# A change to a kernel

A Trainium2 kernel in raw Bass. Each change is traced through the code before it is run; then its result is given, and at the end why.

## The inputs

From the reference program:

~~~python
D_MODEL = 1024
BATCH = 1
SEQ = 512
DEPTH = 1
CHUNK = 64
N_META = 16
Q_BLOCK = 128
EPS = 1e-6
ROPE_THETA = 10000.0
CONV_W = 256
CONV_K = 3
MLA_HEADS = 8
QK_NOPE = 64
QK_ROPE = 32
QK_HEAD = QK_NOPE + QK_ROPE
V_HEAD = 64
MLA_W = MLA_HEADS * V_HEAD
Q_RANK = 256
KV_RANK = 128
RET_HEADS = 4
RET_HEAD = 64
RET_W = RET_HEADS * RET_HEAD
D_MIX = CONV_W + MLA_W + RET_W
IN_SPLITS = (CONV_W, CONV_W, CONV_W, CONV_W, Q_RANK, KV_RANK, QK_ROPE, MLA_W, RET_W, RET_W, RET_W, RET_W)
D_IN = int(np.sum(IN_SPLITS))
IN_OFFSETS = tuple(int(o) for o in np.cumsum(IN_SPLITS)[:-1])
MEM_LEN = 256
GLA_HEADS = 4
GLA_DK = D_MODEL // 8
GLA_DV = D_MODEL // 4
GLA_GATE_RANK = 16
GLA_GATE_TEMP = 16.0
GLA_CHUNK = 64
DSA_HEADS = 8
DSA_KV_HEADS = 2
DSA_HEAD_DIM = 128
IDX_HEADS = 8
IDX_DIM = 64
IDX_TOPK_MAX = 256
MEM_HEADS = 4
MEM_HEAD_DIM = D_MODEL // 4
N_GROUPS = 4
EXPERTS_PER_GROUP = 4
N_EXPERTS = N_GROUPS * EXPERTS_PER_GROUP
EXPERT_TOPK = 2
D_EXPERT = D_MODEL // 4
def setup_inputs(seed=0):
    out = dict(first_inputs(seed))
    for name, value in second_inputs(seed + 1).items():
        if name != "x":
            out[name + "_2"] = value
    return out
def setup_inputs(seed=0):
    import zlib
    import numpy as np
    out = dict(_drawn_inputs(seed))
    spreads = {}
    factors = {'conv_b': 3.946,
     'q_a_norm': 5.877,
     'kv_a_norm': 3.555,
     'q_norm': 8.0,
     'k_norm': 4.273,
     'g_mem_2': 6.32,
     'gla_norm_2': 31.957,
     'dsa_q_norm_2': 28.918,
     'dsa_k_norm_2': 26.239,
     'idx_k_norm_2': 14.692,
     'mem_q_norm_2': 8.0,
     'mem_k_norm_2': 7.805,
     'b_r1_2': 61.921,
     'b_r2_2': 56.877,
     'b_gla_a2_2': 3.387,
     'g_ffn_2': 8.0}
    for name, (base, spread) in spreads.items():
        noise = np.random.default_rng([zlib.crc32(name.encode()), seed]).standard_normal(out[name].shape)
        drawn = base * np.exp(spread * noise) if base else spread * noise
        out[name] = jnp.asarray(drawn.astype(out[name].dtype))
    for name, factor in factors.items():
        out[name] = (out[name] * factor).astype(out[name].dtype)
    return out
~~~

## The kernel

This version passes the check below. Parts that the changes do not touch are left out, as marked.

~~~python
from contextlib import ExitStack
import numpy as np
import concourse.bass as bass
from concourse import mybir
F32 = mybir.dt.float32
F32R = mybir.dt.float32r
ALU = mybir.AluOpType
ACTF = mybir.ActivationFunctionType
X = mybir.AxisListType.X
P = 128
D = 1024
KC = D // P
SEQ = 512
NT = SEQ // P
# ... lines 15 to 29 left out
D_EXP = 256
# ... lines 31 to 33 left out
SPLIT_SLOTS = 4
UNIT = 1024
# ... lines 36 to 60 left out
    def after(self, *key):
        section, value = self.known.get(key, (self.section, 1)) if not self.ends else self.known[key]
        return self.sems[section], value
    def end_of(self, section):
        return self.sems[section], self.ends.get(section, 1)
def weight_items(w):
    items = {}
    def add(name, src, cols, chunks=KC, per=2):
# ... lines 69 to 116 left out
    items["router"] = [(list(range(KC)), 20, [
        (0, 4, w["w_r1_2"][0].rearrange("(k p) n -> p k n", p=P)),
        (4, 20, w["w_r2_2"][0].rearrange("(k p) n -> p k n", p=P))])]
    for e in range(N_EXP):
        units = []
        for k0 in range(0, KC, 2):
# ... lines 123 to 127 left out
    for e in range(N_EXP):
        for n in range(2):
            add(f"down{e}{n}", w["w_down_2"][0, e], [(512 * n, 512 * n + 512)], chunks=2)
    return items
E_UNITS = 6
E_SLOTS = 12
def make_order():
    order = [("constants",), ("norm", "h")]
# ... lines 136 to 150 left out
            order += [("mla_transposes", j // NT)]
        if j < n:
            order += [("mla_scores", j)]
    order += pieces
    order += [("ret_norm",), ("mix_one",), ("item", "w_out0"), ("item", "w_out1"), ("barrier", "gla")]
    order += [("norm", "h2")]
    order += [("item", n) for n in ("small2", "gla_q", "gla_k")]
    order += [("gla_low",), ("gla_decays", 0), ("item", "gla_v0"), ("gla_decays", 1), ("item", "gla_v1")]
    for h in range(GLA_H):
        order += [("gla_states", h), ("gla_values", h)]
        if h + 2 < GLA_H:
            order += [("gla_decays", h + 2)]
        if h == 1:
            order += [("gla_rstd", 0), ("item", "gla_g0")]
    order += [("gla_rstd", 1), ("item", "gla_g1"), ("item", "gate00"), ("mix", "gla")]
    order += [("item", n) for n in ("w_o00", "gate01", "w_o01")]
    order += [("barrier", "dsa"), ("idx_key",), ("item", "idx_q")]
    order += [("idx_scores", t) for t in range(1, NT)]
    order += [("item", "dsa_kv"), ("item", "dsa_q0"), ("dsa_prepare", "k"), ("item", "dsa_q1"), ("dsa_prepare", "q0")]
    order += [("dsa_prepare", "q1"), ("barrier", "dsa2")]
    n = NT * DSA_H
    for j in range(n + 3):
        order += [("dsa_values", j - 3)] * (j >= 3) + [("dsa_turn", j - 2)] * (2 <= j < n + 2) + [("dsa_scores", j)] * (j < n)
    order += [("item", n) for n in ("gate10", "w_o10", "gate11", "w_o11")]
    order += [("barrier", "mem"), ("norm", "mem")]
    order += [("item", n) for n in ("mem_kv0", "mem_kv1", "mem_kv2", "mem_kv3", "mem_q0")]
    order += [("mem_prepare", "k"), ("item", "mem_q1"), ("mem_prepare", "q0"), ("mem_prepare", "q1"), ("barrier", "mem2")]
    n = NT * MEM_H
    for j in range(n + 3):
        order += [("mem_values", j - 3)] * (j >= 3) + [("mem_turn", j - 2)] * (2 <= j < n + 2) + [("mem_scores", j)] * (j < n)
    order += [("item", n) for n in ("gate20", "w_o20", "gate21", "w_o21")]
    order += [("mix", "merged"), ("item", "w_out20"), ("item", "w_out21")]
    order += [("barrier", "experts"), ("norm", "ffn"), ("split_x",), ("item", "router"), ("weights", 4), ("route",)]
    order += [("sort",), ("resort",), ("weights", E_UNITS)]
# ... lines 185 to 192 stand in the diff
        if 2 <= v < n + 2:
# ... lines 194 to 199 stand in the diff
    return ["start"] + [step[1] for step in order if step[0] == "barrier"]
NORMS = {"h": "ln_w", "h2": "g_mix_2", "ffn": "g_ffn_2", "mem": "g_mem_2"}
def program(nc, w, out, known):
    order = make_order()
    items = weight_items(w)
    units, first_unit = [], {}
    for step in order:
        if step[0] == "item":
            first_unit[step[1]] = len(units)
            units += items[step[1]]
    expert_unit = len(units)
    for e in range(N_EXP):
        units += items[f"expert{e}"] + items[f"down{e}0"] + items[f"down{e}1"]
    with ExitStack() as ctx:
        base = 16512
        def sb(name, shape, at_kb, dt=F32):
            assert base + at_kb * 1024 + 4 * int(np.prod(shape[1:])) <= nc.sbuf_usable_end, name
            return nc.alloc_sbuf_tensor_at(name, shape, dt, offset=base + round(at_kb * 32) * 32)
        def semaphore(name):
            return ctx.enter_context(nc.semaphore(name))
        ps = ctx.enter_context(nc.psum_tensor("ps", [P, 8, 512], F32))
        psf = ps[:, :, :].rearrange("p b n -> p (b n)")
        raw = sb("raw", [P, RAW_SLOTS, UNIT], 0)
        w_hi = sb("w_hi", [P, SPLIT_SLOTS, UNIT], 16, F32R)
        w_lo = sb("w_lo", [P, SPLIT_SLOTS, UNIT], 32, F32R)
        act_hi = sb("act_hi", [P, KC, L], 48, F32R)
        act_lo = sb("act_lo", [P, KC, L], 64.5, F32R)
        mix_hi = sb("mix_hi", [P, KC, SEQ], 81, F32R)
        mix_lo = sb("mix_lo", [P, KC, SEQ], 97, F32R)
        x1 = sb("x1", [P, NT, D], 113)
        gains = sb("gains", [P, 64], 129)
        ident = sb("ident", [P, P], 129.25)
        gla_mask = sb("gla_mask", [P, P], 129.75)
        dsa_mask = sb("dsa_mask", [P, P], 130.25)
        mask_q = sb("mask_q", [1, P], 130.75)
        mask_k = sb("mask_k", [1, CHUNK], 131.25)
        ones = sb("ones", [P, 2], 131.5)
# ... lines 237 to 243 left out
        meta_t = sb("meta_t", [P, KC, N_META], 106)
# ... lines 245 to 332 left out
        mem_hi = sb("mem_hi", [P, KC, MEM], SC + 41.5, F32R)
        mem_lo = sb("mem_lo", [P, KC, MEM], SC + 49.5, F32R)
# ... lines 335 to 341 left out
        hid = sb("hid", [P, 3, D_EXP], SC + 48)
        e_silu = sb("e_silu", [P, 2, D_EXP], SC + 51)
        hid_hi = sb("hid_hi", [P, 2, D_EXP], SC + 53, F32R)
        hid_lo = sb("hid_lo", [P, 2, D_EXP], SC + 55, F32R)
# ... lines 346 to 383 left out
        PE = Progress(nc, ctx, "tensor", sections, known)
        ACT = Progress(nc, ctx, "scalar", sections, known)
        DVE = Progress(nc, ctx, "vector", sections, known)
        POOL = Progress(nc, ctx, "gpsimd", sections, known)
# ... lines 388 to 393 left out
        def barrier(eng, section):
            before = sections[sections.index(section) - 1]
            for other in (PE, ACT, DVE, POOL):
# ... lines 397 to 410 left out
        def split_slot(g):
            if g < expert_unit:
                return w_hi[:, g % SPLIT_SLOTS, :], w_lo[:, g % SPLIT_SLOTS, :]
            i = (g - expert_unit) % E_SLOTS
            if i < 8:
                hi, lo = (w_hi, w_lo) if i < 4 else (more_hi, more_lo)
# ... lines 417 to 421 left out
        def slot_free(g):
# ... lines 423 to 427 left out
            return ("unit", expert_unit - 1) if i < 8 else ("resorted", KC - 1)
# ... lines 429 to 438 left out
        def ITEM_NEEDS(name):
            if name in ("conv_a", "conv_b", "latent", "k_rope", "mla_z", "ret_qk", "ret_vz"):
                return [(DVE, ("lo", "h", KC - 1)), (DVE, ("meta_lo", "h"))]
# ... lines 442 to 445 left out
            if name in ("w_out0", "w_out1"):
                return [(DVE, ("conv_lo", 1)), (DVE, ("mix_lo", KC - 1))]
            if name.startswith(("small2", "gla", "gate", "idx", "dsa", "mem_q")):
                return [(DVE, ("lo", "h2", KC - 1))]
            if name.startswith("mem_kv"):
                return [(DVE, ("lo", "mem", KC - 1))]
            if name.startswith("w_o0"):
                return [(DVE, ("mix_lo", "gla", KC - 1))]
            if name.startswith("w_o1"):
                return [(DVE, ("mix_lo", "dsa", KC - 1))]
            if name.startswith("w_out2"):
                return [(DVE, ("mix_lo", "merged", KC - 1))]
            if name.startswith("w_o2"):
                return [(DVE, ("mix_lo", "mem", KC - 1))]
            if name == "router":
                return [(DVE, ("lo", "ffn", KC - 1))]
# ... lines 462 to 513 left out
        def _(sp):
# ... lines 515 to 517 left out
            sp.dma_start(ident[:, :], w["c_ident"]).then_inc(const_in, 16)
# ... lines 519 to 525 left out
            for g, (chunks, n, pieces) in enumerate(units):
                if g >= RAW_SLOTS:
                    sp.wait_ge(*POOL.after("w_lo", g - RAW_SLOTS))
# ... lines 529 to 536 left out
        def _(pool):
            pool.memset(g_rows[:, :], 0.0).then_inc(zeroed, 1)
            pool.memset(ones[:, :], 1.0).then_inc(zeroed, 1)
# ... lines 540 to 552 left out
            def split_low(upto):
                for g in range(fill[0], upto):
# ... lines 555 to 558 left out
                    pool.tensor_tensor(lo[:, 0:a], raw[:, g % RAW_SLOTS, 0:a], hi[:, 0:a].bitcast(F32),
                                       ALU.subtract).then_inc(*POOL.done(("w_lo", g)))
                fill[0] = max(fill[0], upto)
            def mla_norm_keys(t):
# ... lines 563 to 566 left out
                pool.tensor_tensor(x3, x3, ss[0:rows, 4, at:at + 8].unsqueeze(2).to_broadcast([rows, MLA_H, QKH]),
                                   ALU.mult).then_inc(*POOL.done(("hn1", "k", t)))
                pool.wait_ge(*POOL.after("hn1", "k", t))
                pool.tensor_tensor(x3, x3, qk_gain[0:rows, 1, :].unsqueeze(1).to_broadcast([rows, MLA_H, QKH]),
                                   ALU.mult).then_inc(*POOL.done(("hn2", "k", t)))
            for step, *a in order:
                if step == "mla_norm":
                    mla_norm_keys(a[0])
                elif step == "barrier":
                    barrier(pool, a[0])
                    POOL.section = a[0]
                    if a[0] == "experts":
                        pool.memset(all_ones[:, :], 1.0).then_inc(*POOL.done(("all_ones",)))
                elif step == "item":
                    split_low(min(expert_unit, first_unit[a[0]] + len(items[a[0]]) + 2))
                elif step == "weights":
                    split_low(min(len(units), expert_unit + a[0]))
                elif step == "split_x":
                    for t in range(NT):
                        pool.wait_ge(*ACT.after("xs_hi", t))
                        pool.tensor_tensor(xs_lo[:, t, :], xs[:, t, :], xs_hi[:, t, :].bitcast(F32),
                                           ALU.subtract).then_inc(*POOL.done(("xs_lo", t)))
        n_gain_dmas = len(GAINS) + 2
        @block.tensor
        def _(pe):
            readers = {b: [] for b in range(8)}
            def claim(bank, *who):
                for engine, key in readers[bank]:
                    pe.wait_ge(*engine.after(*key))
                readers[bank] = list(who)
            def product(dst, l_hi, l_lo, r_hi, r_lo, start, stop, skip=False):
                pe.matmul(dst, l_hi, r_hi, start=start, stop=False, skip_group_check=skip)
                pe.matmul(dst, l_hi, r_lo, start=False, stop=False, skip_group_check=skip)
                return pe.matmul(dst, l_lo, r_hi, start=False, stop=stop, skip_group_check=skip)
            def item(name):
                its = items[name]
                g0 = first_unit[name]
# ... lines 604 to 621 left out
                for u, (chunks, n, _) in enumerate(its):
                    g = g0 + u
                    pe.wait_ge(*POOL.after("w_lo", g))
                    wh = w_hi[:, g % SPLIT_SLOTS, 0:len(chunks) * n].rearrange("p (k n) -> p k n", n=n)
                    wl = w_lo[:, g % SPLIT_SLOTS, 0:len(chunks) * n].rearrange("p (k n) -> p k n", n=n)
                    n_all = n_acc + meta_row
                    for b in range(n_all):
# ... lines 629 to 631 left out
                        for j, k in enumerate(chunks):
# ... lines 633 to 638 left out
                            else:
                                rows = slice(off + P * b, off + P * b + P) if b < NT else slice(0, P)
                                dst = ps[:, bank, n * b:n * b + n] if small else ps[:, bank, 0:n]
                                mm = product(dst, a_hi[:, k, rows], a_lo[:, k, rows], wh[:, j, :], wl[:, j, :],
                                             first, last, skip=small)
# ... lines 644 to 648 left out
                    for b in range(meta_blocks):
                        if u == 0 and b == 0:
                            claim(4, *item_readers(name, "meta"))
                        for j, k in enumerate(chunks):
                            at = P * (b + (2 if name == "latent" else 0))
                            cols = slice(at, at + P)
                            mm = product(ps[:, 4, N_META * b:N_META * (b + 1)], wh[:, j, cols], wl[:, j, cols],
                                         a_hi[:, k, 0:N_META], a_lo[:, k, 0:N_META],
                                         u == 0 and j == 0 and b == 0, u == last_u and j == len(chunks) - 1, skip=True)
                    if meta_blocks:
                        mm.then_inc(*PE.done(("unit", g), *([("acc", name, "meta")] if u == last_u else [])))
            def norm(name):
                tiles = NORM_TILES[name]
                full = [t for t in tiles if t[2] == P]
                for k in range(KC):
                    bank = 4 + k % 4
                    claim(bank, (DVE, ("lo", name, k)))
                    for i, (_, scaled, _) in enumerate(full):
                        pe.wait_ge(*DVE.after("scaled", name, i))
                        tr = pe.transpose(ps[:, bank, P * i:P * i + P], scaled[:, P * k:P * k + P], ident[:, :])
                    tr.then_inc(*PE.done(("T", name, k)))
                if len(full) < len(tiles):
                    claim(3, (DVE, ("meta_t", name)))
                    pe.wait_ge(*DVE.after("scaled", name, len(full)))
                    for k in range(KC):
                        tr = pe.transpose(ps[:, 3, N_META * k:N_META * (k + 1)], tiles[-1][1][:, P * k:P * k + P],
                                          ident[0:N_META, 0:N_META])
                    tr.then_inc(*PE.done(("T", name, "meta")))
            def attention_transposes(tag, h, width, q_bank, k_bank, q_src, k_src):
                claim(q_bank, (ACT, ("qT", tag, h)))
                for t in range(NT):
                    tr = pe.transpose(ps[0:width, q_bank, P * t:P * t + P], q_src(t), ident[:, :])
                tr.then_inc(*PE.done(("qT", tag, h)))
                claim(k_bank, (DVE, ("kT", tag, h)))
                claim(k_bank + 1, (DVE, ("kT", tag, h)))
                pe.transpose(ps[0:width, k_bank, SEQ - N_META:SEQ], k_src(NT)[0:N_META, :], ident[0:N_META, 0:N_META])
                for t in range(NT):
                    tr = pe.transpose(ps[0:width, k_bank + 1, P * t:P * t + P], k_src(t), ident[:, :])
                tr.then_inc(*PE.done(("kT", tag, h)))
# ... lines 688 to 700 left out
            def mla_turn(j):
# ... lines 702 to 704 left out
                pe.transpose(ps[0:N_META, 7, 0:P], prob[:, j % 3, 0:N_META], ident[:, :]).then_inc(*PE.done(("PTm", "mla", j)))
                claim(6, (ACT, ("PT", "mla", j)))
                for b in range(t + 1):
                    tr = pe.transpose(ps[:, 6, P * b:P * b + P], prob[:, j % 3, N_META + P * b:N_META + P * (b + 1)], ident[:, :])
                tr.then_inc(*PE.done(("PT", "mla", j)))
# ... lines 710 to 745 left out
            def gla_low():
                pe.wait_ge(*ACT.after("sm2"))
                claim(6, (ACT, ("low_t",)))
                for t in range(NT):
                    tr = pe.transpose(ps[0:16, 6, P * t:P * t + P], sm2[:, t, 0:16], ident[:, :])
                tr.then_inc(*PE.done(("low_t",)))
# ... lines 752 to 758 left out
            def gla_states(h):
# ... lines 760 to 766 left out
                for t in range(NT):
                    tr = pe.transpose(ps[:, 6, P * t:P * t + P], g_ke[:, s, P * t:P * t + P], ident[:, :])
                tr.then_inc(*PE.done(("g_keT", h)))
# ... lines 770 to 804 left out
            def mix(tag):
                for c in range(KC):
                    bank = 4 + c % 4
                    claim(bank, (DVE, ("mix_lo", tag, c)))
                    for t in range(NT):
                        pe.wait_ge(*MIX_NEEDS(tag, c, t))
                        src = go if tag == "gla" else merged
                        tr = pe.transpose(ps[:, bank, P * t:P * t + P], src[:, t, P * c:P * c + P], ident[:, :])
                    tr.then_inc(*PE.done(("mixT", tag, c)))
            def idx_key():
                claim(6, (ACT, ("ikT",)))
                for t in range(NT):
                    pe.wait_ge(*DVE.after("ik2", t))
                    tr = pe.transpose(ps[:, 6, P * t:P * t + P], ik2[:, t, :], ident[:, :])
                tr.then_inc(*PE.done(("ikT",)))
# ... lines 820 to 829 left out
            def head_transposes(tag, c, src, last_needed):
                bank = 4 + c % 4
                claim(bank, (ACT, (tag, c)))
                for t in range(len(src)):
                    pe.wait_ge(*DVE.after(*last_needed[t]))
                    tr = pe.transpose(ps[:, bank, P * t:P * t + P], src[t], ident[:, :])
                tr.then_inc(*PE.done((tag, c)))
# ... lines 837 to 852 left out
            def dsa_turn(j):
# ... lines 854 to 856 left out
                for b in range(j % NT + 1):
                    tr = pe.transpose(ps[:, bank, P * b:P * b + P], d_prob[:, j % 3, P * b:P * b + P], ident[:, :])
                tr.then_inc(*PE.done(("d_PT", j)))
# ... lines 860 to 870 left out
            def mem_prepare(part):
                if part == "k":
                    for c in range(KC):
# ... lines 874 to 886 left out
            def mem_turn(j):
                pe.wait_ge(*DVE.after("m_norm", j))
                claim(6, (ACT, ("m_PT", j)))
                for b in range(2):
                    tr = pe.transpose(ps[:, 6, P * b:P * b + P], m_prob[:, j % 3, P * b:P * b + P], ident[:, :])
                tr.then_inc(*PE.done(("m_PT", j)))
# ... lines 893 to 896 left out
                    bank = MEM_BANKS[2 * h + c]
                    if t == 0:
                        claim(bank, (DVE, ("mix_lo", "mem", 2 * h + c)))
                    for b in range(2):
                        mm = pe.matmul(ps[:, bank, P * t:P * t + P], mv[:, b, 2 * P * h + P * c:2 * P * h + P * (c + 1)],
                                       m_probT[:, j % 2, P * b:P * b + P], start=(b == 0), stop=(b == 1))
                mm.then_inc(*PE.done(("m_O", j)))
            def sort():
                pe.wait_ge(*DVE.after("hot"))
                pe.wait_ge(*POOL.after("all_ones"))
                pe.wait_ge(sort_in, 32)
                claim(6, (DVE, ("counts",)))
                pe.matmul(ps[:, 6, 0:16], before_t[:, :], rt[:, 3, :], start=True, stop=True, skip_group_check=True)
                pe.matmul(ps[:, 6, 16:32], all_ones[:, :], rt[:, 3, :], start=True, stop=True,
                          skip_group_check=True).then_inc(*PE.done(("counts",)))
                for t in range(NT):
                    pe.wait_ge(*DVE.after("perm", t))
                pe.wait_ge(*DVE.after("combine"))
                claim(7, (DVE, ("combine_s",)))
                for s in range(NT):
                    for t in range(NT):
                        mm = pe.matmul(ps[:, 7, N_EXP * s:N_EXP * (s + 1)], perm[:, t, P * s:P * s + P].bitcast(F32),
                                       combine[:, t, :], start=(t == 0), stop=(t == NT - 1), skip_group_check=True)
                mm.then_inc(*PE.done(("combine_s",)))
            def resort():
                for t in range(NT):
                    pe.wait_ge(*POOL.after("xs_lo", t))
                for k in range(KC):
                    bank = k % 4
                    claim(bank, (DVE, ("s_lo", k)))
                    for t in range(NT):
                        for i, x in enumerate((xs_hi, xs_lo)):
                            mm = pe.matmul(ps[:, bank, :], x[:, t, P * k:P * k + P], perm[:, t, :], start=(t + i == 0),
                                           stop=(t == NT - 1 and i == 1))
# ... lines 931 to 978 stand in the diff
                            mm = product(ps[:, b0 + n, :], hid_hi[:, v % 2, P * c:P * c + P], hid_lo[:, v % 2, P * c:P * c + P],
# ... lines 980 to 986 stand in the diff
                    claim(bank, (ACT, ("permT", s)))
                    for t in range(NT):
                        tr = pe.transpose(ps[:, bank, P * t:P * t + P], perm[:, t, P * s:P * s + P].bitcast(F32), ident[:, :])
                    tr.then_inc(*PE.done(("permT", s)))
                for t in range(NT):
                    for n in range(2):
                        bank = (2 + 2 * t + n) % 8
                        claim(bank, (DVE, ("x", LAST, t)))
                        for s in range(NT):
                            pe.wait_ge(*ACT.after("permT", s))
                            pe.wait_ge(*DVE.after("y_lo", s))
                            p = permT[:, s, P * t:P * t + P]
                            pe.matmul(ps[:, bank, :], p, y_hi[:, s, 512 * n:512 * n + 512], start=(s == 0), stop=False)
                            mm = pe.matmul(ps[:, bank, :], p, y_lo[:, s, 512 * n:512 * n + 512], start=False, stop=(s == NT - 1))
                        mm.then_inc(*PE.done(("unsorted", t, n)))
            def latent_sums():
                pe.wait_ge(zeroed, 2)
                pe.wait_ge(*ACT.after("latent_sq", "meta"))
                claim(6, (DVE, ("lat_v",)))
                for t in range(NT):
                    for c in range(2):
                        pe.matmul(ps[:, 6, t:t + 1], cq_sq[:, c, P * t:P * t + P], ones[:, 0:1], start=(c == 0), stop=(c == 1))
                for t in range(NT):
                    pe.matmul(ps[:, 6, NT + t:NT + t + 1], ckv_sq[:, N_META + P * t:N_META + P * (t + 1)], ones[:, 0:1],
                              start=True, stop=True)
                pe.matmul(ps[0:N_META, 6, 8:9], ckv_sq[:, 0:N_META], ones[:, 0:1], start=True,
                          stop=True).then_inc(*PE.done(("lat_ss",)))
            def mix_one():
                for c in range(6):
                    bank = 6 + c % 2
                    claim(bank, (DVE, ("mix_lo", 2 + c)))
                    for t in range(NT):
                        if c < 4:
                            src = y_mla[:, t, P * c:P * c + P]
# ... lines 1021 to 1023 left out
                        tr = pe.transpose(ps[:, bank, P * t:P * t + P], src, ident[:, :])
                    tr.then_inc(*PE.done(("mixT", 2 + c)))
            active = []
            pe.wait_ge(const_in, 80)
            for step, *a in order:
                if step == "constants":
                    pe.wait_ge(gains_in, 16 * n_gain_dmas)
                    claim(7, (DVE, ("gains",)))
                    pe.transpose(ps[:, 7, 0:64], g_rows[:, :], ident[0:64, 0:64]).then_inc(*PE.done(("gains",)))
# ... lines 1033 to 1053 left out
                    mix_one(*a)
                elif step == "gla_low":
                    gla_low(*a)
                elif step == "gla_decays":
                    gla_decays(*a)
                elif step == "gla_states":
                    gla_states(*a)
                elif step == "gla_values":
                    gla_values(*a)
                elif step == "mix":
                    mix(*a)
                elif step == "idx_key":
                    idx_key(*a)
                elif step == "idx_scores":
                    idx_scores(*a)
                elif step == "dsa_prepare":
                    dsa_prepare(*a)
                elif step == "dsa_scores":
                    dsa_scores(*a)
                elif step == "dsa_turn":
                    dsa_turn(*a)
                elif step == "dsa_values":
                    dsa_values(*a)
                elif step == "mem_prepare":
                    mem_prepare(*a)
                elif step == "mem_scores":
                    mem_scores(*a)
                elif step == "mem_turn":
                    mem_turn(*a)
                elif step == "mem_values":
                    mem_values(*a)
                elif step == "sort":
                    sort()
                elif step == "resort":
                    resort()
                    pe.wait_ge(*DVE.after("flags"))
                    active = [pe.value_load(flags[0:1, i:i + 1], min_val=0, max_val=1) for i in range(16)]
                elif step == "up":
                    up(*a)
                elif step == "turn":
                    turn(*a)
                elif step == "down":
                    down(*a)
                elif step == "unsort":
                    unsort()
                elif step == "barrier":
                    barrier(pe, a[0])
                    PE.section = a[0]
        @block.scalar
        def _(act):
            fill = [0]
            def split_high(upto):
                for g in range(fill[0], upto):
                    chunks, n, _ = units[g]
                    a = len(chunks) * n
                    act.wait_ge(w_landed[g % RAW_SLOTS], landed[g])
                    if slot_free(g):
                        act.wait_ge(*PE.after(*slot_free(g)))
                    nc.scalar.activation(split_slot(g)[0][:, 0:a], raw[:, g % RAW_SLOTS, 0:a], ACTF.Copy).then_inc(*ACT.done(("w_hi", g)))
                fill[0] = max(fill[0], upto)
            def rsqrt_start(key, v):
                act.wait_ge(*DVE.after("v", *key))
                nc.scalar.activation(v[1], v[0], ACTF.Ln).then_inc(*ACT.done(("ln", *key)))
                act.wait_ge(*ACT.after("ln", *key))
                nc.scalar.activation(v[1], v[1], ACTF.Exp, scale=-0.5).then_inc(*ACT.done(("y0", *key)))
            def norm(name):
                tiles = NORM_TILES[name]
                if name == "h":
                    act.wait_ge(x_in, 80)
                if name == "mem":
                    act.wait_ge(mem_landed, 32)
                act.wait_ge(*DVE.after("ss0", name))
                for i, (src, scaled, rows) in enumerate(tiles):
                    for key in NORM_NEEDS(name, i):
# ... lines 1128 to 1134 left out
                for k in range(KC):
# ... lines 1136 to 1236 left out
                    for t in range(NT):
                        act.wait_ge(*PE.after("acc", name, t))
                        i = NT * n + t
                        if i >= 2:
                            act.wait_ge(*DVE.after(tag + "q_ss", i - 2))
                        else:
                            act.wait_ge(*DVE.after(tag + "k_ss", 2 + i))
                        nc.scalar.activation(d_sq[:, i % 2, :], ps[:, t, :], ACTF.Square).then_inc(*ACT.done((tag + "q_sq", i)))
                        nc.scalar.activation(dq[:, t, 512 * n:512 * n + 512], ps[:, t, :],
                                             ACTF.Copy).then_inc(*ACT.done(("dq" if tag == "d" else "mq", n, t)))
                elif name == "dsa_kv":
                    for t in range(NT):
                        act.wait_ge(*PE.after("acc", name, t))
                        if t >= 2:
                            act.wait_ge(*DVE.after("dk_ss", t - 2))
                        nc.scalar.activation(d_sq[:, t % 2, 0:256], ps[:, t, 0:256], ACTF.Square).then_inc(*ACT.done(("dk_sq", t)))
                        nc.scalar.activation(dk[:, t, :], ps[:, t, 0:256], ACTF.Copy).then_inc(*ACT.done(("dk", t)))
                        nc.scalar.activation(dv[:, t, :], ps[:, t, 256:512], ACTF.Copy).then_inc(*ACT.done(("dv", t)))
                elif name.startswith("mem_kv"):
                    n = int(name[-1])
                    for t in range(2):
                        act.wait_ge(*PE.after("acc", name, t))
                        if n < 2:
                            if n:
                                act.wait_ge(*DVE.after("mk_ss", t))
                            nc.scalar.activation(d_sq[:, t, :], ps[:, t, :], ACTF.Square).then_inc(*ACT.done(("mk_sq", 2 * n + t)))
                        dst = (mk if n < 2 else mv)[:, t, 512 * (n % 2):512 * (n % 2) + 512]
                        nc.scalar.activation(dst, ps[:, t, :], ACTF.Copy).then_inc(*ACT.done(("mkv", n, t)))
            def resort():
                for k in range(KC):
                    act.wait_ge(*PE.after("resorted", k))
                    nc.scalar.activation(mix_hi[:, k, :], ps[:, k % 4, :], ACTF.Copy,
                                         scale=col("g_ffn_2", k)).then_inc(*ACT.done(("s_hi", k)))
            def up(v):
                act.wait_ge(*PE.after("up", v))
                if v >= 2:
                    act.wait_ge(*DVE.after("hid", v - 2))
                done = ACT.done(("e_silu", v))
                nc.scalar.activation(e_silu[:, v % 2, :], ps[:, v % 2, 0:D_EXP], ACTF.Silu).then_inc(*done)
            def turn(v):
                act.wait_ge(*PE.after("turn", v))
# ... lines 1278 to 1284 stand in the diff
                    nc.scalar.activation(permT[:, s, :], ps[:, s % 2, :], ACTF.Copy).then_inc(*ACT.done(("permT", s)))
                for s in range(NT):
                    act.wait_ge(*DVE.after("y", NT * (N_EXP - 1) + s))
                    nc.scalar.activation(y_hi[:, s, :], y_exp[:, s, :], ACTF.Copy).then_inc(*ACT.done(("y_hi", s)))
            def gla_low():
                act.wait_ge(*PE.after("low_t"))
                nc.scalar.activation(low_t[:, :], ps[0:16, 6, :], ACTF.Copy).then_inc(*ACT.done(("low_t",)))
            def gla_decays(h):
                s = h % 2
                act.wait_ge(*PE.after("g_z", h))
                if h:
                    act.wait_ge(*DVE.after("g_la", h - 1))
                nc.scalar.activation(gz[:, :], ps[:, 7, :], ACTF.Identity, bias=col("b_gla_a2_2", h)).then_inc(*ACT.done(("g_z", h)))
                act.wait_ge(*ACT.after("g_z", h))
                if h:
                    act.wait_ge(*ACT.after("g_dec", h - 1))
                nc.scalar.activation(gab[:, :], gz[:, :], ACTF.Abs).then_inc(*ACT.done(("g_ab", h)))
                act.wait_ge(*ACT.after("g_ab", h))
                nc.scalar.activation(gex[:, :], gab[:, :], ACTF.Exp, scale=-1.0).then_inc(*ACT.done(("g_ex", h)))
                act.wait_ge(*ACT.after("g_ex", h))
                nc.scalar.activation(gex[:, :], gex[:, :], ACTF.Ln, bias=1.0).then_inc(*ACT.done(("g_ln", h)))
                act.wait_ge(*DVE.after("g_lc", h))
                if h >= 2:
                    act.wait_ge(*PE.after("g_o", h - 2, NT - 1))
                k = 1.0 / 16
                nc.scalar.activation(g_ke[:, s, :], glc[:, :], ACTF.Exp, scale=k).then_inc(*ACT.done(("g_e3", h)))
                nc.scalar.activation(g_qd[:, s, :], gab[:, :], ACTF.Exp, scale=k).then_inc(*ACT.done(("g_e1", h)))
                nc.scalar.activation(g_ki[:, s, :], gab[:, :], ACTF.Exp, scale=-k).then_inc(*ACT.done(("g_e2", h)))
                nc.scalar.activation(g_dec[:, s, :], gab[:, CHUNK - 1::CHUNK], ACTF.Exp, scale=k).then_inc(*ACT.done(("g_dec", h)))
            def gla_states(h):
                act.wait_ge(*PE.after("g_keT", h))
                nc.scalar.activation(g_keT[:, h % 2, :], ps[:, 6, :], ACTF.Copy).then_inc(*ACT.done(("g_keT", h)))
            def gla_values(h):
                for t in range(NT):
# ... lines 1319 to 1326 left out
            def mix(tag):
                for c in range(KC):
# ... lines 1329 to 1381 left out
            def mem_prepare(part):
                a, b = HEAD_STATS["mem", part]
                rsqrt_start(("mem", part), (ss[:, 3, a:b], ss[:, 4, a:b]))
                if part == "k":
                    for c in range(KC):
# ... lines 1387 to 1476 left out
            steps = {"mla_sums": mla_sums, "mla_scores": mla_scores, "mla_turn": mla_turn, "ret_values": ret_values,
# ... lines 1478 to 1482 left out
                     "up": up, "turn": turn, "unsort": unsort}
            for step, *a in order:
# ... lines 1485 to 1503 left out
                elif step == "weights":
# ... lines 1505 to 1525 left out
        def _(dve):
# ... lines 1527 to 1536 left out
            def norm(name):
# ... lines 1538 to 1549 left out
                for k in range(KC):
# ... lines 1551 to 1554 left out
                if name == "h":
                    dve.wait_ge(*PE.after("T", name, "meta"))
                    g = gains[:, GAINS["ln_w"]:GAINS["ln_w"] + KC].unsqueeze(2).to_broadcast([P, KC, N_META])
                    dve.tensor_tensor(meta_t[:, :, :], ps[:, 3, 0:KC * N_META].rearrange("p (k n) -> p k n", k=KC), g,
# ... lines 1559 to 1732 left out
            def mix(tag):
                for c in range(KC):
# ... lines 1735 to 1900 left out
                    return so[:, row, :].rearrange("p (g t) -> p g t", g=4)
                hot = rt[:, 3, :].rearrange("p (t g) -> p t g", g=4)
                link(dve.memset(so[:, 0, :], 1.0))
                dve.wait_ge(*PE.after("counts"))
                link(dve.tensor_copy(by_tile(1), ps[:, 6, 16:32].rearrange("p (t g) -> p t g", g=4)))
                link(dve.tensor_tensor_scan(so[:, 2, :], so[:, 0, :], so[:, 1, :], 0.0, ALU.mult, ALU.add))
                link(dve.tensor_tensor(so[:, 3, :], so[:, 2, :], so[:, 1, :], ALU.subtract))
                dve.tensor_tensor(by_tile(4), ps[:, 6, 0:16].rearrange("p (t g) -> p t g", g=4), by_tile(3),
                                  ALU.add).then_inc(*DVE.done(("counts",)))
                dve.wait_ge(*DVE.after("counts"))
                link(dve.tensor_tensor(by_tile(4), by_tile(4), hot, ALU.mult))
                link(dve.tensor_reduce(so[:, 5, 0:4], by_tile(4), X, ALU.add))
                dve.wait_ge(sort_in, 32)
                for t in range(NT):
                    dve.tensor_scalar(perm[:, t, :], iota[:, :], so[:, 5, t:t + 1], None,
                                      ALU.is_equal).then_inc(*DVE.done(("perm", t)))
                link(dve.tensor_tensor(by_group(6), by_group(2)[:, :, NT - 1:NT].to_broadcast([P, 4, NT]),
                                       iota[:, 0:SEQ:P].unsqueeze(1).to_broadcast([P, 4, NT]), ALU.is_gt))
                link(dve.tensor_tensor(by_group(7), by_group(3)[:, :, 0:1].to_broadcast([P, 4, NT]),
                                       iota[:, P - 1:SEQ:P].unsqueeze(1).to_broadcast([P, 4, NT]), ALU.is_le))
                link(dve.tensor_tensor(so[:, 6, :], so[:, 6, :], so[:, 7, :], ALU.mult))
                dve.tensor_copy(flags[:, :], so[:, 6, :]).then_inc(*DVE.done(("flags",)))
                dve.wait_ge(*PE.after("combine_s"))
                dve.tensor_copy(combine_s[:, :, :], ps[:, 7, 0:NT * N_EXP].rearrange("p (t n) -> p t n", n=N_EXP)
                                ).then_inc(*DVE.done(("combine_s",)))
                dve.wait_ge(*DVE.after("combine_s"))
            def resort():
                for k in range(KC):
                    dve.wait_ge(*ACT.after("s_hi", k))
                    low_part(("s_lo", k), mix_lo[:, k, :], ps[:, k % 4, :], mix_hi[:, k, :], col("g_ffn_2", k))
                for t in range(NT):
                    dve.memset(y_exp[:, t, :], 0.0).then_inc(*DVE.done(("y", t - NT)))
            def flag(v):
                return active[NT * (v // NT // 4) + v % NT] != 0
# ... lines 1935 to 1962 stand in the diff
                    op.then_inc(*done)
                with dve.Else():
                    skip(2, v, done)
            def unsort():
                for s in range(NT):
                    dve.wait_ge(*ACT.after("y_hi", s))
                    dve.tensor_tensor(y_lo[:, s, :], y_exp[:, s, :], y_hi[:, s, :].bitcast(F32),
                                      ALU.subtract).then_inc(*DVE.done(("y_lo", s)))
                for t in range(NT):
                    for n in range(2):
                        dve.wait_ge(*PE.after("unsorted", t, n))
                        x = x1[:, t, 512 * n:512 * n + 512]
                        op = dve.tensor_tensor(x, ps[:, (2 + 2 * t + n) % 8, :], x, ALU.add)
                    op.then_inc(*DVE.done(("x", LAST, t)))
            def conv():
                for b in range(2):
                    y = cy[:, b, :]
                    dve.wait_ge(*DVE.after("cu", b))
                    dve.wait_ge(*DVE.after("cu", "meta"))
                    dve.tensor_scalar(y, cu[:, b, N_META:], col("conv_w", 4 + b), col("conv_b", b), ALU.mult,
                                      ALU.add).then_inc(*DVE.done(("cy2", b)))
                    for j in (1, 0):
                        dve.wait_ge(*DVE.after(f"cy{j + 1}", b))
                        at = N_META - 2 + j
                        dve.scalar_tensor_tensor(y, cu[:, b, at:at + SEQ], col("conv_w", 2 * j + b), y, ALU.mult,
                                                 ALU.add).then_inc(*DVE.done((f"cy{j}", b)))
                    dve.wait_ge(*DVE.after("cy0", b))
                    dve.wait_ge(*ACT.after("cb", b))
                    dve.tensor_tensor(y, y, cb[:, b, :], ALU.mult).then_inc(*DVE.done(("cyb", b)))
                    dve.wait_ge(*DVE.after("cyb", b))
                    dve.wait_ge(*ACT.after("cz", b))
                    dve.tensor_tensor(y, y, cz[:, b, :], ALU.mult).then_inc(*DVE.done(("cy", b)))
                    dve.wait_ge(*ACT.after("conv_hi", b))
                    low_part(("conv_lo", b), mix_lo[:, b, :], y, mix_hi[:, b, :])
# ... lines 1997 to 2026 left out
            def mla_norm(t):
                rows = P if t < NT else N_META
                for kind, x in (("q", q_sb), ("k", k_sb)):
# ... lines 2030 to 2039 left out
                    else:
                        dve.wait_ge(*POOL.after("hn2", "k", t))
# ... lines 2042 to 2097 left out
            steps = {"item": item, "norm": norm, "conv": conv, "latent_sums": latent_sums, "mla_sums": mla_sums,
# ... lines 2099 to 2103 left out
                     "mem_values": mem_values, "route": route, "sort": sort, "up": up, "turn": turn, "add": add,
# ... lines 2105 to 2130 left out
        for engine, p in (("tensor", PE), ("scalar", ACT), ("vector", DVE), ("gpsimd", POOL)):
# ... lines 2132 to 2187 left out
~~~

## The check

Each version is built for the chip and then run in the instruction-level simulator with its race detector on. The run must end, and the outputs must be finite and agree with the reference within bounds. A version can fail by a data race, a semaphore race, a deadlock, NaN or inf, wrong values, a read of memory that it has not written, or a refusal by the build. The simulator fills memory that was never written with NaN and refuses most reads of bytes that still belong to an earlier tile.

## Change 1, to the kernel above

~~~diff
--- before.py
+++ after.py
@@ -185,8 +185,6 @@
     n = NT * N_EXP
     for v in range(n + 3):
         if v < n:
-            if v % NT:
-                order += [("weights", E_UNITS * (v // NT + 1) + 2 * (v % NT))]
             order += [("up", v)]
         if v >= 3:
             order += [("down", v - 3)]
@@ -194,6 +192,8 @@
             order += [("turn", v - 2)]
         if v >= 3:
             order += [("add", v - 3)]
+        if v < n and v % NT:
+            order += [("weights", E_UNITS * (v // NT + 1) + 2 * (v % NT))]
     order += [("unsort",)]
     return order
 def sections_of(order):
@@ -931,48 +931,43 @@
                     mm.then_inc(*PE.done(("resorted", k)))
             def flag(v):
                 return active[NT * (v // NT // 4) + v % NT] != 0
+            def skip(done):
+                pe.matmul(ps[0:1, 3, 0:1], ones[:, 0:1], ones[:, 0:1], start=True, stop=True).then_inc(*done)
             def up(v):
                 e, s = divmod(v, NT)
                 g0 = expert_unit + E_UNITS * e
-                if v == 0:
-                    pe.wait_ge(*DVE.after("s_lo", KC - 1))
-                if s == 0:
-                    for i in range(4):
-                        pe.wait_ge(*POOL.after("w_lo", g0 + i))
                 bank = v % 2
-                claim(bank, (DVE, ("hid", v)))
                 done = PE.done(("up", v), *([("unit", g0 + i) for i in range(4)] if s == NT - 1 else []))
                 with pe.If(flag(v)):
+                    pe.wait_ge(*POOL.after("w_lo", g0 + 3))
+                    claim(bank, (ACT, ("e_silu", v)), (DVE, ("hid", v)))
                     for k in range(KC):
                         wh, wl = [x[:, 512 * (k % 2):512 * (k % 2) + 512] for x in split_slot(g0 + k // 2)]
                         rows = slice(P * s, P * s + P)
                         mm = product(ps[:, bank, :], mix_hi[:, k, rows], mix_lo[:, k, rows], wh, wl, k == 0, k == KC - 1)
                     mm.then_inc(*done)
                 with pe.Else():
-                    pe.matmul(ps[0:1, bank, 0:1], ones[:, 0:1], ones[:, 0:1], start=True, stop=True).then_inc(*done)
+                    skip(done)
             def turn(v):
-                bank = 2 + v % 2
-                pe.wait_ge(*DVE.after("hid", v))
-                claim(bank, (DVE, ("hid_lo", v)))
                 done = PE.done(("turn", v))
                 with pe.If(flag(v)):
+                    pe.wait_ge(*DVE.after("hid", v))
+                    claim(2, (ACT, ("hid_hi", v)), (DVE, ("hid_lo", v)))
                     for c in range(2):
-                        tr = pe.transpose(ps[:, bank, P * c:P * c + P], hid[:, v % 3, P * c:P * c + P], ident[:, :])
+                        tr = pe.transpose(ps[:, 2, P * c:P * c + P], hid[:, v % 3, P * c:P * c + P], ident[:, :])
                     tr.then_inc(*done)
                 with pe.Else():
-                    pe.matmul(ps[0:1, bank, 0:1], ones[:, 0:1], ones[:, 0:1], start=True, stop=True).then_inc(*done)
+                    skip(done)
             def down(v):
                 e, s = divmod(v, NT)
                 g0 = expert_unit + E_UNITS * e + 4
-                if s == 0:
-                    for i in range(2):
-                        pe.wait_ge(*POOL.after("w_lo", g0 + i))
-                pe.wait_ge(*DVE.after("hid_lo", v))
                 b0 = 4 + 2 * (v % 2)
-                claim(b0, (DVE, ("y", v)))
-                claim(b0 + 1, (DVE, ("y", v)))
                 done = PE.done(("down", v), *([("unit", g0 + i) for i in range(2)] if s == NT - 1 else []))
                 with pe.If(flag(v)):
+                    pe.wait_ge(*POOL.after("w_lo", g0 + 1))
+                    pe.wait_ge(*DVE.after("hid_lo", v))
+                    claim(b0, (DVE, ("y", v)))
+                    claim(b0 + 1, (DVE, ("y", v)))
                     for n in range(2):
                         wh, wl = split_slot(g0 + n)
                         for c in range(2):
@@ -980,7 +975,7 @@
                                          wh[:, 512 * c:512 * c + 512], wl[:, 512 * c:512 * c + 512], c == 0, c == 1)
                     mm.then_inc(*done)
                 with pe.Else():
-                    pe.matmul(ps[0:1, b0 + 1, 0:1], ones[:, 0:1], ones[:, 0:1], start=True, stop=True).then_inc(*done)
+                    skip(done)
             def unsort():
                 for s in range(NT):
                     bank = s % 2
@@ -1278,7 +1273,7 @@
                 if v >= 2:
                     act.wait_ge(*PE.after("down", v - 2))
                 done = ACT.done(("hid_hi", v))
-                nc.scalar.activation(hid_hi[:, v % 2, :], ps[:, 2 + v % 2, 0:D_EXP], ACTF.Copy).then_inc(*done)
+                nc.scalar.activation(hid_hi[:, v % 2, :], ps[:, 2, 0:D_EXP], ACTF.Copy).then_inc(*done)
             def unsort():
                 for s in range(NT):
                     act.wait_ge(*PE.after("permT", s))
@@ -1935,28 +1930,28 @@
             def skip(i, v, done):
                 dve.tensor_scalar(skipped[0:1, i, v:v + 1], ones[0:1, 0:1], 1.0, None, ALU.mult).then_inc(*done)
             def up(v):
-                dve.wait_ge(*ACT.after("e_silu", v))
-                if v >= 3:
-                    dve.wait_ge(*PE.after("turn", v - 3))
                 done = DVE.done(("hid", v))
                 with dve.If(flag(v)):
+                    dve.wait_ge(*ACT.after("e_silu", v))
+                    if v >= 3:
+                        dve.wait_ge(*PE.after("turn", v - 3))
                     dve.tensor_tensor(hid[:, v % 3, :], ps[:, v % 2, D_EXP:2 * D_EXP], e_silu[:, v % 2, :], ALU.mult).then_inc(*done)
                 with dve.Else():
                     skip(0, v, done)
             def turn(v):
-                dve.wait_ge(*ACT.after("hid_hi", v))
                 done = DVE.done(("hid_lo", v))
                 with dve.If(flag(v)):
-                    dve.scalar_tensor_tensor(hid_lo[:, v % 2, :], ps[:, 2 + v % 2, 0:D_EXP], 1.0,
+                    dve.wait_ge(*ACT.after("hid_hi", v))
+                    dve.scalar_tensor_tensor(hid_lo[:, v % 2, :], ps[:, 2, 0:D_EXP], 1.0,
                                              hid_hi[:, v % 2, :].bitcast(F32), ALU.mult, ALU.subtract).then_inc(*done)
                 with dve.Else():
                     skip(1, v, done)
             def add(v):
                 e, s = divmod(v, NT)
-                dve.wait_ge(*PE.after("down", v))
-                dve.wait_ge(*DVE.after("y", v - NT))
                 done = DVE.done(("y", v))
                 with dve.If(flag(v)):
+                    dve.wait_ge(*PE.after("down", v))
+                    dve.wait_ge(*DVE.after("y", v - NT))
                     for n in range(2):
                         y = y_exp[:, s, 512 * n:512 * n + 512]
                         op = dve.scalar_tensor_tensor(y, ps[:, 4 + 2 * (v % 2) + n, :], combine_s[:, s, e:e + 1], y, ALU.mult, ALU.add)
~~~

### Trace

1. The diff, hunk by hunk.
 - `make_order`: the `("weights", ...)` step moves from before `("up", v)` to the end of trip v.
 - PE helpers: a new `skip(done)` always writes `ps[0:1, 3, 0:1]`.
 - PE `up`: the v == 0 wait on `("s_lo", KC - 1)` goes. The four `w_lo` waits become one, on g0+3. That wait and the claim of bank v%2 move inside `pe.If`, and the claim gains `(ACT, ("e_silu", v))`.
 - PE `turn`: the bank becomes 2 only; waits and claim go inside the If.
 - PE `down`: waits on `w_lo` g0+1 and `hid_lo`, and the claims of banks 4+2*(v%2) and the next, go inside the If.
 - ACT `turn`: reads bank 2.
 - DVE `up`, `turn`, `add`: waits go inside the If; `turn` reads bank 2.

2. Does the moved weights step starve or deadlock? By hand: `("weights", 6)` comes before the loop. Trip v=1 then gives 8, v=2 gives 10, v=3 gives 12. `up(4)` needs relative unit 9, which is split in trip 2. `down(4)` needs units 10 and 11, split in trip 3. Trip 5 splits units 12 and 13 into slots 0 and 1, which need units 0 and 1 released by `up(3)`. Trip 7 splits units 16 and 17 into slots 4 and 5, released by `down(3)`, issued in trip 6. Trip 63 asks for 6*16+6 = 102, and POOL caps at `len(units)`, 96. No engine waits on a later step of its own peer here, so no cycle.

3. Does one wait on `w_lo` g0+3 cover g0 to g0+2? POOL issues the subtractions in increasing g, each adding to the count that `POOL.after` reads. GpSimd's queue is strict FIFO according to the Trainium skill's TensorE material, but its cores are not mutually synchronised. An instruction's completion needs all eight cores, and the awaited count includes every earlier increment in the section. The count closes this.

4. Do both branches still raise the same counts? PE: `mm.then_inc(*done)` or `skip(done)`. DVE: the operation or its `skip`, each with `done`. ACT has no If in the printed lines. Every key is incremented once in either branch, so later values do not shift.

5. Is `claim` safe inside an If? It updates `readers` in Python whichever branch the machine takes, so a skipped trip drops its waits. Take bank 0 with v=0 active, v=2 skipped, v=4 active. `up(4)` waits for `e_silu(2)` and `hid(2)`. The DVE's `hid(2)` count lies above `hid(0)`, and ACT's `e_silu(2)` above `e_silu(0)`. The counts therefore cover the older readers. ACT also reads bank v%2 in skipped trips, and the added `(ACT, ("e_silu", v))` covers that read. The same holds for bank 2 through `hid_hi` and `hid_lo`, and for banks 4 to 7 through `y`.

6. Does the ACT read of an unwritten bank in a skipped trip return NaN? Banks 0, 1 and 2 were filled by `resort`, whose `bank = k % 4`, with whole 512-column outputs. Finite old values are read, and the `e_silu` or `hid_hi` made from them is not consumed by the skipped DVE branch.

7. Is slot reuse in SBUF still ordered? `hid[v % 3]` waits on `turn(v-3)`, `e_silu[v % 2]` on `hid(v-2)`, and `hid_hi[v % 2]` on `down(v-2)`. An active `down(v-2)` waited for `hid_lo(v-2)`, and a skipped one means the DVE never read that slot. These hold.

8. Now the removed block: `if v == 0: pe.wait_ge(*DVE.after("s_lo", KC - 1))`. What did it guard? The DVE `resort` does `low_part(("s_lo", k), mix_lo[:, k, :], ps[:, k % 4, :], ...)` for k = 0 to 7, each after `ACT.after("s_hi", k)`. `up(0)` reads `mix_hi[:, k, rows]` and `mix_lo[:, k, rows]` for all k from 0 to 7. The removed wait ordered all of those.

9. Does another wait before `up(0)` replace it? Candidates in PE order:
 - PE `resort` claims bank k%4 and sets its reader to `("s_lo", k)`. Its last claims, at k = 4, 5, 6, 7, wait for `s_lo` 0, 1, 2, 3.
 - Then comes `pe.wait_ge(*DVE.after("flags"))`. The DVE issues `flags` in its sort step, before its `resort` step, so that value is below every `s_lo` value.
 - Inside `up(0)`, the wait on `w_lo` g0+3 is relative unit 3, covered by the `("weights", 4)` step that precedes `("route",)`. Its slot i = 3 is released by `("unit", expert_unit - 1)`, so nothing there follows `s_lo`.
 - `claim(0, ...)` waits on `readers[0]`, last set at k = 4: `("s_lo", 4)`.
 The strongest order is thus `s_lo` 4. The DVE writes of `mix_lo[:, 5..7, :]` and ACT writes of `mix_hi[:, 6..7, :]` are ordered with nothing on PE. `mix_hi` chunk 5 also lacks an edge, since `s_lo` 4 does not imply `s_hi` 5.

10. Could `up(0)` be skipped, hiding this? `flag(0)` is `active[0]`: group 0, tile 0. `by_group(7)` there tests a start of 0 against 127, which is true, and `by_group(6)` tests whether the group's end exceeds 0. It is active whenever group 0 has any token. With the router bias factor of 61.921 an empty group 0 cannot be excluded from the printed lines.

11. Is the skipped case any safer? `skip` writes bank 3 with no claim. Bank 3's last readers are ACT `s_hi` 7 and DVE `s_lo` 7, both reading `ps[:, 3, :]` after `resorted` 7. With `up(0)` skipped, PE reaches this write after only the `flags` wait. The Trainium skill's PSUM page says two engines on one bank and quadrant at once is a collision, disjoint columns included. With `up(0)` active but `up(1)` skipped, PE has only `s_lo` 4 behind it, so the same conflict arises. Before the change the removed wait protected every case.

12. Does a later wait arrive in time? `turn(0)`, in trip 2, waits for `hid(0)`, which the DVE issues after all `s_lo`; `up(1)` waits at most for `s_lo` 5. Both come after `up(0)` has read chunks 5 to 7.

13. Could this first appear as another kind? `mix_lo` was written by earlier mixes, so its stale bytes are finite: no NaN and no unwritten read in `mix_lo`. No cycle arises from dropping a wait. Wrong values depend on timing, while the missing order exists on every schedule, so the detector should meet it first. New operands are legal: the skip matmul uses `ones` in SBUF and writes PSUM.

14. Weighing: the moved waits, counts and shared bank 2 all hold. The dropped `s_lo` KC-1 wait leaves the expert matmuls racing with the ACT and DVE splits of the sorted activations, or the skip matmul racing on bank 3. The forecast is a data race at the start of the expert loop.

Verdict before the run: it fails with a data race (chance of passing: 7 in 100).

### Result

The version failed with a data race.

~~~text
RaceCondition: Single-core race (core 0)
READ(mix_hi_54) without proper synchronization with prior op WRITE(mix_hi_54) which is Activation instruction #783, but this READ is only synchronized with Activation instructions through #782.
Prior Instruction I-14426 : ACT Activation wait:S[tensor_done_experts]>=20 out=[dt.float32r@mix_hi_54_set+2560:[[4096, 128], [1, 512]]] in=[dt.float32@ps_set+512:[[4096, 128], [1, 512]], 0, dt.float32@gains_57_set+29:[[64, 128], [1, 1]], 0] func=ActivationFunctionType.Copy  update:S[scalar_done_experts]++1
Current Instruction I-8386 :  PE Matmult out=[dt.float32@ps_set:[[4096, 128], [1, 512]]] in=[dt.float32r@w_hi_50_set+2560:[[4096, 128], [1, 512]], dt.float32r@mix_hi_54_set+2560:[[4096, 128], [1, 128]]] start_tensor_calc=False stop_tensor_calc=False tile_size=(128, 128) tile_position=(0, 0) 
~~~

## Trying a fix

Steps 8 and 9 found this fault. Offset 2560 is chunk 5 of `mix_hi`: PE reads it in `up(0)` into bank 0, ordered through Activation #782, while ACT #783 writes it from bank 1. The dropped `s_lo` wait must return outside the If, which also closes step 11's skip race.

~~~diff
--- before.py
+++ after.py
@@ -938,4 +938,6 @@
                 g0 = expert_unit + E_UNITS * e
                 bank = v % 2
+                if v == 0:
+                    pe.wait_ge(*DVE.after("s_lo", KC - 1))
                 done = PE.done(("up", v), *([("unit", g0 + i) for i in range(4)] if s == NT - 1 else []))
                 with pe.If(flag(v)):
~~~

The DVE raises `s_lo` 7 after waiting for `s_hi` 7, so one wait orders all eight chunks of both halves and every bank 3 reader before either branch of `up(0)`. No increment moves, and the DVE reaches `s_lo` 7 without needing `up(0)`, so no cycle appears. The remaining risk is a second race behind this one, in waits now dropped by skipped trips or in memory whose placement is left out; the traced slots and banks hold, so passing is likely. Chance of passing: 88 in 100.

The patched version failed with a data race.

~~~text
RaceCondition: Single-core race (core 0)
WRITE(hid_hi_166) without proper synchronization with prior op WRITE(hid_hi_166) which is Activation instruction #843, but this WRITE is only synchronized with Activation instructions through #842.
Prior Instruction I-14601 : ACT Activation wait:S[tensor_done_experts]>=64 out=[dt.float32r@hid_hi_166_set:[[512, 128], [1, 256]]] in=[dt.float32@ps_set+1024:[[4096, 128], [1, 256]], 0, 1, 0] func=ActivationFunctionType.Copy  update:S[scalar_done_experts]++1
Current Instruction I-14619 : ACT Activation wait:S[tensor_done_experts]>=70 out=[dt.float32r@hid_hi_166_set:[[512, 128], [1, 256]]] in=[dt.float32@ps_set+1024:[[4096, 128], [1, 256]], 0, 1, 0] func=ActivationFunctionType.Copy  update:S[scalar_done_experts]++1
~~~

### A second try, on top of the first

The race on `mix_hi` chunk 5 is gone; another that it hid now shows. Both writes fill slot 0 of `hid_hi`. After `resorted` 7 at count 22, `down(u)` has PE count 28+3u, so waits 64 and 70 name `down(12)` and `down(14)`: the writes are `turn(14)`, ACT #843, and `turn(16)`. Formerly DVE `turn` waited for `hid_hi` and PE `down` for `hid_lo` even when skipped; moved inside the If, those waits vanish, so skipped `down(14)` proves nothing about #843. Step 7 checked the DVE reader, not this second write. ACT can wait for its own increment. `e_silu` has the same slip through skipped `hid(v - 2)`. ACT supplies these waits and one on `hid_lo(v - 1)`, keeping skips wait-free.

~~~diff
--- before.py
+++ after.py
@@ -1269,10 +1269,14 @@
                 if v >= 2:
                     act.wait_ge(*DVE.after("hid", v - 2))
+                    act.wait_ge(*ACT.after("e_silu", v - 2))
                 done = ACT.done(("e_silu", v))
                 nc.scalar.activation(e_silu[:, v % 2, :], ps[:, v % 2, 0:D_EXP], ACTF.Silu).then_inc(*done)
             def turn(v):
                 act.wait_ge(*PE.after("turn", v))
+                if v:
+                    act.wait_ge(*DVE.after("hid_lo", v - 1))
                 if v >= 2:
                     act.wait_ge(*PE.after("down", v - 2))
+                    act.wait_ge(*ACT.after("hid_hi", v - 2))
                 done = ACT.done(("hid_hi", v))
                 nc.scalar.activation(hid_hi[:, v % 2, :], ps[:, 2, 0:D_EXP], ACTF.Copy).then_inc(*done)
~~~

ACT now proves its older write complete before refilling either two-slot buffer, whichever branch PE and DVE take. All three new waits name increments of earlier trips, and the DVE's `hid_lo(v - 1)` needs nothing from ACT beyond `hid_hi(v - 1)`, so no cycle arises and no count moves. `hid` and `hid_lo` stay ordered because their active writes wait along active readers. What remains is a race in `unsort` buffers or weight slots whose placement is left out. Chance of passing: 84 in 100.

The patched version passed the check.

The patch cures both faults; the patched version was not run on a chip. No run tests the `e_silu` wait alone. In the reported pair `turn(14)` and `turn(16)` were both skipped, so no engine reads either value: for that pair the wait on ACT's own count answers only the check. The first try's "traced slots and banks hold" was false for `hid_hi` and, by the code, for `e_silu`. The second's "nothing from ACT beyond" overlooks `e_silu(v + 1)`, also earlier. Unconditional DVE waits could serve the buffers in place of ACT's waits on its own counts, for `hid_hi` with ACT's wait on `hid_lo(v - 1)` kept.

## Why change 1 failed

The deciding rule comes from the Trainium skill's overview page: engines run in parallel and only semaphores order them. Before the change, the v == 0 wait protected all eight chunks. A chip could multiply stale `mix_hi` bytes; harm is possible there (not run).

The second fault's rule: a count proves another engine's work only if the engine that raises it waited for that work, in the branch taken or earlier, and the check wants a second write to a buffer ordered after the first even when ACT makes both.

The trace in hindsight. The forecast was right for the first run. Step 9 decided it, including "`s_lo` 4 does not imply `s_hi` 5".

Step 7 is false in "These hold" for `hid_hi[v % 2]`, as the second run showed, and by the code for `e_silu[v % 2]`. The gap needs a run of skipped trips, since an active PE `turn` claims bank 2 and so waits for the `hid_hi` of the trip before. Step 14's "moved waits, counts and shared bank 2 all hold" repeats the error. For bank 2 it holds: a skipped `turn(v)` claims nothing, but PE `down(v - 1)`, issued before it, waits for `hid_lo(v - 1)` whenever DVE `hid_lo(v - 1)` reads the bank.

Step 11's second fault, `skip` on bank 3 against `s_lo` 7, is absent from the patched version through the restored wait. Its "only the `flags` wait" overlooks the PE `resort` claims, which reach `s_lo` 3; the conclusion stands, since the bank's last reader is `s_lo` 7. Step 10's doubt is likely settled: the active branch's matmul was reported. Step 2's slot releases rest partly on `slot_free` lines left out, and its 96 counts the expert units alone: `len(units)` is `expert_unit` more.

To carry over. When a one-time wait is removed and the remaining waits are claims on reused banks, work out which index the last claim reaches, and compare it with every index the first consumer reads. When waits move inside a branch, trace the skipped branch too, for each engine that still does its work there.
